# A change to a kernel

A Trainium2 kernel in Tile. Each change is traced through the code before it is run; then its result is given, and at the end why.

## The inputs

From the reference program:

~~~python
D_MODEL = 2048
BATCH = 1
SEQ = 256
DEPTH = 1
GRID_W = 64
CTX_LEN = 256
EPS = 1e-6
POOL_GROUPS = 4
POOL_WINDOWS = (2, 4, 8, 16)
POOL_W = D_MODEL // 2
POOL_GC = POOL_W // POOL_GROUPS
POOL_OUT = D_MODEL // POOL_GROUPS
FOUR_GROUPS = 4
FOUR_W = D_MODEL // 2
FOUR_GC = FOUR_W // FOUR_GROUPS
D_SSD = D_MODEL
HEAD_DIM = 64
SSD_HEADS = D_SSD // HEAD_DIM
SSD_GROUPS = 4
HEADS_PER_GROUP = SSD_HEADS // SSD_GROUPS
D_STATE = 128
CONV_W = 5
CHUNK = 128
D_FF = ((8 * D_MODEL // 3 + 255) // 256) * 256
XBC = D_SSD + 2 * SSD_GROUPS * D_STATE
SSD_IN = XBC + 2 * SSD_HEADS
Z_OFF = SSD_IN
POOL_OFF = Z_OFF + D_SSD
FOUR_OFF = POOL_OFF + POOL_W
GATE_OFF = FOUR_OFF + FOUR_W
N_IN = GATE_OFF + 3 * D_MODEL
kernel_name = "hybrid_pool_fourier_ssd_prefix_dit"
_drawn_inputs = setup_inputs
def setup_inputs(seed: int = 0) -> dict:
    key = jax.random.key(seed)
    ks = jax.random.split(key, 26)
    f32 = jnp.float32
    nrm = lambda k, shape, s: jax.random.normal(k, shape, f32) * s
    dt0 = jnp.exp(jax.random.uniform(ks[12], (DEPTH, 2, SSD_HEADS), f32, math.log(1e-3), math.log(1e-1)))
    return {
        "x": nrm(ks[0], (BATCH, SEQ, D_MODEL), 1.0),
        "c": nrm(ks[1], (BATCH, D_MODEL), 1.0),
        "ctx": nrm(ks[2], (BATCH, CTX_LEN, D_MODEL), 1.0),
        "c_ctx": nrm(ks[3], (D_MODEL,), 1.0),
        "w_ada": nrm(ks[4], (DEPTH, D_MODEL, 6 * D_MODEL), 0.5 * D_MODEL ** -0.5),
        "b_ada": nrm(ks[5], (DEPTH, 6 * D_MODEL), 0.01),
        "norm_mix_w": 1.0 + nrm(ks[6], (DEPTH, D_MODEL), 0.05),
        "norm_ffn_w": 1.0 + nrm(ks[7], (DEPTH, D_MODEL), 0.05),
        "w_in": nrm(ks[8], (DEPTH, D_MODEL, N_IN), D_MODEL ** -0.5),
        "conv_w": nrm(ks[9], (DEPTH, CONV_W, XBC), CONV_W ** -0.5),
        "conv_b": nrm(ks[10], (DEPTH, XBC), 0.01),
        "a_log": jnp.log(jax.random.uniform(ks[11], (DEPTH, 2, SSD_HEADS), f32, 1.0, 16.0)),
        "dt_bias": dt0 + jnp.log(-jnp.expm1(-dt0)),
        "d_skip": 1.0 + nrm(ks[13], (DEPTH, SSD_HEADS), 0.1),
        "ssd_norm_w": 1.0 + nrm(ks[14], (DEPTH, D_SSD), 0.05),
        "w_ssd_out": nrm(ks[15], (DEPTH, D_SSD, D_MODEL), D_SSD ** -0.5),
        "w_pool": nrm(ks[16], (DEPTH, POOL_GROUPS, POOL_GC, POOL_OUT), POOL_GC ** -0.5),
        "pool_scale": 1.0 + nrm(ks[17], (DEPTH, D_MODEL), 0.05),
        "w_fourier": nrm(ks[18], (DEPTH, FOUR_W, D_MODEL), FOUR_W ** -0.5),
        "w_out": nrm(ks[19], (DEPTH, D_MODEL, D_MODEL), D_MODEL ** -0.5),
        "w_ffn_gate": nrm(ks[20], (DEPTH, D_MODEL, D_FF), D_MODEL ** -0.5),
        "w_ffn_up": nrm(ks[21], (DEPTH, D_MODEL, D_FF), D_MODEL ** -0.5),
        "w_ffn_down": nrm(ks[22], (DEPTH, D_FF, D_MODEL), D_FF ** -0.5),
        "final_norm_w": 1.0 + nrm(ks[23], (D_MODEL,), 0.05),
    }
def setup_inputs(seed=0):
    import zlib
    import numpy as np
    out = dict(_drawn_inputs(seed))
    spreads = {}
    factors = {'ctx': 5.477,
     'c_ctx': 5.234,
     'b_ada': 4.558,
     'norm_mix_w': 3.438,
     'norm_ffn_w': 3.723,
     'conv_b': 59.61,
     'd_skip': 200.0,
     'ssd_norm_w': 23.834,
     'pool_scale': 6.794}
    for name, (base, spread) in spreads.items():
        noise = np.random.default_rng([zlib.crc32(name.encode()), seed]).standard_normal(out[name].shape)
        drawn = base * np.exp(spread * noise) if base else spread * noise
        out[name] = __import__('jax').numpy.asarray(drawn.astype(out[name].dtype))
    for name, factor in factors.items():
        out[name] = (out[name] * factor).astype(out[name].dtype)
    return out
~~~

## The kernel

This version passes the check below. Parts that the changes do not touch are left out, as marked.

~~~python
from contextlib import ExitStack
import numpy as np
import concourse.bacc as bacc
import concourse.bass as bass
import concourse.tile as tile
from concourse import mybir
from concourse._compat import with_exitstack
from concourse.bass_utils import run_bass_kernel_spmd
F32 = mybir.dt.float32
F32R = mybir.dt.float32r
AF = mybir.ActivationFunctionType
ALU = mybir.AluOpType
P = 128
D = 2048
KT = D // P
# ... lines 16 to 21 left out
HD = 64
XBC = 3072
B_OFF = 2048
C_OFF = 2560
# ... lines 26 to 32 left out
CH = 512
# ... lines 34 to 53 left out
CC_ID = 640
CC_SEL = 768
CC_N = 770
CONV_AT = {2: 43, 3: 50}
LEAD, RAWS, PARTS = 2, 5, 3
HS, QS = 28, 17
APART, APART2 = 3, 3
# ... lines 61 to 67 stand in the diff
    nc = tc.nc
    x, cx = io["x"], io["ctx"]
    w_ada, w_in = io["w_ada"], io["w_in"]
    V, S, T = nc.vector, nc.scalar, nc.tensor
    def pool(name, bufs, **kw):
        return ctx.enter_context(tc.tile_pool(name=name, bufs=bufs, **kw))
    cst = pool("cst", 1)
# ... lines 75 to 87 left out
    def Q(shape, dt=F32, nme="q"):
        return qp.tile(shape, dt, tag="Q", name=nm(nme))
    def acc(shape=(P, CH)):
        return psp.tile(list(shape), F32, tag="acc", name=nm("acc"))
    def aux(shape=(P, CH)):
        return psp.tile(list(shape), F32, tag="aux", name=nm("aux"))
# ... lines 94 to 96 left out
    def split(hi, lo, src):
        S.copy(hi, src)
        V.tensor_tensor(lo, src, hi.bitcast(F32), ALU.subtract)
    def rows(w, k0, nk, c0, n):
        return w[k0 * P : (k0 + nk) * P, c0 : c0 + n].rearrange("(k p) n -> p k n", p=P)
    def mm3(out, ah, al, bh, bl, first, last):
        T.matmul(out, ah, bh, start=first, stop=False)
        T.matmul(out, ah, bl, start=False, stop=False)
        T.matmul(out, al, bh, start=False, stop=last)
    stages = []
    at = {"load": 0, "split": 0, "run": 0}
    beside = []
    ended = set()
    def load_upto(k):
        while at["load"] < min(k, len(stages)):
            st = stages[at["load"]]
            at["load"] += 1
            if st.src is not None:
                st.raw = wp.tile([P, 2, st.n], F32, tag="raw", name=nm("raw"), bufs=RAWS)
                load(st.raw, st.src)
            for unit in st.extra:
                unit.raw = wp.tile([P, 2 * CH], F32, tag="raw", name=nm("araw"), bufs=RAWS)
                load(unit.raw, unit.src)
    def split_upto(k):
        while at["split"] < min(k, len(stages)):
            st = stages[at["split"]]
            at["split"] += 1
            if st.src is not None:
                if st.held:
                    hi, lo = H([P, 2, st.n], F32R, nme="hhi"), H([P, 2, st.n], F32R, nme="hlo")
                else:
                    hi = wp.tile([P, 2, st.n], F32R, tag="hi", name=nm("whi"), bufs=PARTS)
                    lo = wp.tile([P, 2, st.n], F32R, tag="lo", name=nm("wlo"), bufs=PARTS)
                split(hi, lo, st.raw)
                st.parts = (hi, lo)
            for unit in st.extra:
                credit[0] -= 1.2
                unit.run()
    def spawn(key, gen, front=False):
        beside.insert(0, (key, gen)) if front else beside.append((key, gen))
    def step(entry):
        try:
            return next(entry[1]) or 0.0
        except StopIteration:
            ended.add(entry[0])
            beside.remove(entry)
            return 0.0
    def need(*keys):
        for key in keys:
            while key not in ended:
                credit[0] -= abs(step(next(e for e in beside if e[0] == key)))
    credit = [0.0]
    def side(room):
        credit[0] = min(credit[0] + room, 3.0)
        for entry in list(beside):
            while credit[0] > 0.2 and entry in beside:
                cost = step(entry)
                credit[0] -= abs(cost)
                if cost >= 0:
                    break
    def stream():
# ... lines 158 to 165 stand in the diff
            if again is not None:
                for _ in again:
                    side(st.room)
            if st.room:
                side(st.room)
            for f in st.after:
                f()
            at["run"] += 1
    def add(src, n, mm, **kw):
        stages.append(Stage(src, n, mm, **kw))
        return stages[-1]
# ... lines 177 to 188 left out
    for t in range(4):
        src = (x if t < 2 else cx)[(t % 2) * P : (t % 2 + 1) * P, :]
        halves = [H([P, 1024], nme="xt") for _ in range(2)]
        for i, h in enumerate(halves):
            load(h, src[:, i * 1024 : (i + 1) * 1024])
        tok.append(halves)
        if t == 0:
            load(cc, io["cc"])
    S.activation(C([P, 1], nme="pre"), eps, AF.Tanh)
    sil = C([P, 32], nme="sil")
    th = C([P, 32], nme="th")
    S.activation(th, pp[:, PP_C : PP_C + 32], AF.Tanh, scale=0.5)
    V.scalar_tensor_tensor(sil, th, 1.0, pp[:, PP_C : PP_C + 32], ALU.add, ALU.mult)
    V.tensor_scalar(sil, sil, 0.5, None, ALU.mult)
    stat = Q([P, KT, 32], nme="stat")
# ... lines 204 to 218 left out
    def scale_rows(t):
# ... lines 220 to 225 left out
        S.activation(r, r, AF.Sqrt, bias=eps, scale=1.0 / D)
# ... lines 227 to 229 left out
    def turn_in(t):
        for i in range(4):
            v = tok[t][i // 2][:, (i % 2) * CH : (i % 2 + 1) * CH]
            ps = aux([P, 2, 2, P])
            for k in range(4):
                T.transpose(ps[:, k // 2, k % 2, :], v[:, k * P : (k + 1) * P], ID)
# ... lines 236 to 251 left out
    def ada_tile(j, i):
        if j >= 8:
            return
        if i == 0:
            aps[j] = aux()
        p = i % 4
        o = slice(i // 4 * 256, (i // 4 + 1) * 256)
        for k in range(4):
            T.matmul(aps[j][32 * k : 32 * k + 32, o], stat[:, 4 * p + k, :], raws[j, i][:, k, :],
                     start=p == 0, stop=p == 3)
        if i == 7:
            aps[j, "sb"] = Q([P, CH], nme="adasb")
            S.copy(aps[j, "sb"], aps[j])
    def ada_sums(j):
        if j >= 8:
            return
        for i in range(4):
            T.matmul(aps[j][:, 2 * i : 2 * i + 2], aps[j, "sb"][:, i * P : (i + 1) * P], SEL, start=True, stop=True)
    def modulate(j):
        if j >= 8:
            return
        k2 = slice(2 * j, 2 * j + 2)
        def col(o):
            return pp[:, o + 2 * j : o + 2 * j + 2].unsqueeze(2).to_broadcast([P, 2, 2])
# ... lines 276 to 281 left out
        for k in range(2):
            kt = 2 * j + k
            for s in range(2):
                v = xnT[j][:, k, s * 256 : (s + 1) * 256]
                V.tensor_scalar(v, v, Am[:, kt, s : s + 1], Sm[:, kt, s : s + 1], ALU.mult, ALU.add)
            S.copy(hh[j][:, k, :], xnT[j][:, k, :])
            yield
        for k in range(2):
            V.tensor_tensor(hl[j][:, k, :], xnT[j][:, k, :], hh[j][:, k, :].bitcast(F32), ALU.subtract)
# ... lines 291 to 303 left out
    def feature(ps, parts, j, o, first, last):
        hi, lo = parts
        for k in range(2):
            mm3(ps, hi[:, k, o : o + P], lo[:, k, o : o + P], hh[j][:, k, :], hl[j][:, k, :],
# ... lines 308 to 316 left out
    def stage_x0(j):
        def mm(parts):
# ... lines 319 to 332 left out
            for k in range(2):
                kt = 2 * j + k
# ... lines 335 to 341 left out
    b_acc.extend(acc() for _ in range(4))
# ... lines 343 to 364 left out
    Af = C([P, KT], nme="Af")
    Sf = C([P, KT], nme="Sf")
    gm = [None] * 4
    gf = [None] * 4
    SH_F, SC_F, G_M, G_F = 6144, 8192, 4096, 10240
    class Ada:
        held = []
# ... lines 372 to 375 left out
        def run(self):
            kt = self.kt
            if kt == 0:
                Ada.held[:] = [wp.tile([P, 2 * CH], F32, tag="adacc", name=nm("adacc"), bufs=1)]
# ... lines 380 to 394 left out
        for i, (hi, lo) in enumerate(parts):
# ... lines 396 to 432 left out
    def plan_ada(units, a, b):
        at_ = [k for k in range(a, b) if stages[k].src is not None]
        for i, u in enumerate(units):
            stages[at_[i * len(at_) // len(units)]].extra.append(Ada(*u))
# ... lines 437 to 439 left out
        S.activation(o, src, AF.Identity, bias=cwh[:, 120 + ct : 121 + ct], scale=w[2])
# ... lines 441 to 451 left out
    def both(a, b):
        live = [a, b]
        while live:
            cost = 0.0
# ... lines 456 to 462 left out
    def cs(ap):
        return ap[0:64, :]
    ddt = C([P, 4, P], nme="ddt")
    dah = C([P, 2, 64], F32R, nme="dah")
# ... lines 467 to 470 left out
    def decays():
        dd, v, e, z = (Q([P, CH], nme="dt") for _ in range(4))
        p_, z2 = dd, e
# ... lines 474 to 477 left out
        S.activation(cs(e), cs(z), AF.Exp, scale=-1.0)
# ... lines 479 to 486 left out
        V.tensor_scalar(cs(p_), cs(z2), 1.0 / 15, None, ALU.mult)
        yield -1.6
        for i, n in enumerate((13, 11, 9, 7, 5, 3)):
            V.scalar_tensor_tensor(cs(p_), cs(p_), 1.0 / n, cs(z2), ALU.add, ALU.mult)
            yield -0.6
        V.scalar_tensor_tensor(cs(p_), cs(p_), 1.0, cs(z), ALU.add, ALU.mult)
        V.tensor_scalar(cs(v), cs(v), 0.0, None, ALU.max)
        V.scalar_tensor_tensor(dd[0:64, :], cs(p_), 2.0, cs(v), ALU.mult, ALU.add)
# ... lines 495 to 497 left out
        ps = aux()
        for t in range(4):
            T.transpose(ps[:, t * P : (t + 1) * P], dd[:, t * P : (t + 1) * P], ID)
        yield 0.0
        S.copy(ddt.rearrange("p a b -> p (a b)"), ps)
        split(dah, dal, ddt[:, 0:2, 64:128])
        yield 0.3
        def daf(t):
            return ddt[:, t, 64:96]
        def dab(t):
            return ddt[:, t, 96:128]
        ps = aux([P, 12, 32])
# ... lines 510 to 516 left out
        for i, terms in enumerate(sums):
            for q, (m, r) in enumerate(terms):
                T.matmul(ps[:, i, :], m, r, start=q == 0, stop=q == len(terms) - 1)
        yield 0.0
        S.activation(ex, ps, AF.Exp)
        yield 0.0
        V.tensor_tensor(wl[:, 0, :], ddt[:, 0, 0:32], ex[:, 4, :], ALU.mult)
        V.tensor_tensor(wl[:, 1, :], ddt[:, 1, 32:64], ex[:, 5, :], ALU.mult)
        V.tensor_tensor(wc[:, 0], ddt[:, 2:4, 0:32], ex[:, 6:8, :], ALU.mult)
        V.tensor_tensor(wc[:, 1], ddt[:, 2:4, 32:64], ex[:, 8:10, :], ALU.mult)
# ... lines 527 to 534 left out
    def conv_x(g):
        while at["run"] < CONV_AT.get(g, 0):
# ... lines 537 to 540 left out
    def bh(ap, n):
        return ap.unsqueeze(2).to_broadcast([P, ap.shape[1], n])
    def v8(ap):
        return ap.rearrange("p (h d) -> p h d", d=HD)
    y = [None] * 4
    def ssd(g):
        xs = xs_of[g]
        hs = slice(8 * g, 8 * g + 8)
        Bl = BT[g // 2][:, g % 2, 0]
        Cg = CT[0][:, g, :]
        btk = Q([P, 4, P], nme="btk")
        def turn_x(t):
            ps = aux()
            for ct in range(4):
                T.transpose(ps[:, ct * P : (ct + 1) * P], xs[ct // 2][:, ct % 2, t // 2, (t % 2) * P : (t % 2 + 1) * P], ID)
            return ps
        ps = aux()
        for t in range(4):
            T.transpose(ps[:, t * P : (t + 1) * P], BT[g // 2][:, g % 2, t // 2, (t % 2) * P : (t % 2 + 1) * P], ID)
# ... lines 560 to 563 left out
        for t in (2, 3):
            for d in range(2):
                xc[d][t - 2] = Q([P, CH], nme="xc")
                V.tensor_tensor(v8(xc[d][t - 2]), v8(px), bh(wc[:, d, t - 2, hs], HD), ALU.mult)
# ... lines 568 to 570 left out
        st = H([P, 2, CH], nme="st")
        st2 = H([P, 2, CH], nme="st2")
        xl = H([P, 2, CH], nme="xl")
        xwl = [None, None]
        pst = []
        for d in range(2):
            ps = aux()
            for t in range(2):
                T.matmul(ps, btk[:, 2 + t, :], xc[d][t], start=t == 0, stop=t == 1)
            pst.append(ps)
        yield 0.0
        for d in range(2):
            S.copy(st[:, d, :], pst[d])
        px = turn_x(0)
        yield 0.0
        for t in range(2):
            S.copy(xl[:, t, :], px)
            xwl[t] = Q([P, CH], nme="xwl")
            V.tensor_tensor(v8(xwl[t]), v8(px), bh(wl[:, t, hs], HD), ALU.mult)
            if t == 0:
                px = turn_x(1)
            V.tensor_tensor(v8(st2[:, t, :]), v8(st[:, t, :]), bh(ex[:, 10 + t, hs], HD), ALU.mult)
            yield 1.2
        pst = []
        for d in range(2):
            ps = aux()
            T.matmul(ps, btk[:, d, :], xwl[d], start=True, stop=True)
            pst.append(ps)
        pcb = aux([P, 2, P])
        for t in range(2):
            T.matmul(pcb[:, t, :], Bl[:, t * P : (t + 1) * P], Cg[:, t * P : (t + 1) * P], start=True, stop=True)
# ... lines 602 to 605 left out
        cbf = Q([P, 2, P], nme="cbf")
        cbb = Q([P, 2, P], nme="cbb")
        V.tensor_tensor(cbf, pcb, LE.unsqueeze(1).to_broadcast([P, 2, P]), ALU.mult)
        V.tensor_tensor(cbb, pcb, GE.unsqueeze(1).to_broadcast([P, 2, P]), ALU.mult)
        y[g] = H([P, 2, CH], nme="y")
        def cross(t):
            pf = aux()
            T.matmul(pf, Cg[:, t * P : (t + 1) * P], (st if t == 0 else st2)[:, 0, :], start=True, stop=True)
            pb = aux()
            T.matmul(pb, Cg[:, t * P : (t + 1) * P], (st2 if t == 0 else st)[:, 1, :], start=True, stop=True)
# ... lines 616 to 618 left out
        for t in range(2):
            pf, pb = pfb
            V.tensor_tensor(v8(y[g][:, t, :]), v8(pf), bh(ex[:, t, hs], HD), ALU.mult)
            tmp = Q([P, CH], nme="yo")
            V.tensor_tensor(v8(tmp), v8(pb), bh(ex[:, 2 + t, hs], HD), ALU.mult)
            if t == 0:
                pfb = cross(1)
            yield 1.2
            V.tensor_tensor(y[g][:, t, :], y[g][:, t, :], tmp, ALU.add)
        yield 0.6
# ... lines 629 to 682 stand in the diff
        return lh[kt // 4][:, kt % 4, s], ll[kt // 4][:, kt % 4, s]
    def pair_op(ph, pl):
        def op(kt, t):
            s = slice(t * P, (t + 1) * P)
            return ph[kt // 4][:, kt % 4, s], pl[kt // 4][:, kt % 4, s]
        return op
    def mm_pair(ps, op, p, parts, ts, first, last):
        hi, lo = parts
        for t in ts:
            for k in range(2):
                ah, al = op(2 * p + k, t)
                mm3(ps[t], ah, al, hi[:, k, :], lo[:, k, :], first and k == 0, last and k == 1)
    def tokens(w, k0, nk, c0, op, done, first=None):
        ps = []
        n = nk // 2
        for p in range(n):
            def mm(parts, p=p):
                if p == 0:
                    ps.extend((acc(), acc()))
                mm_pair(ps, op, p, parts, range(2), p == 0, p == n - 1)
            st = add(rows(w, k0 + 2 * p, 2, c0, CH), CH, mm, first=first if p == 0 else None)
        st.after.append(lambda: done(ps))
    def phase_c():
        cacc, cin = [], []
        def done():
            CT.append(H([P, 4, 256], nme="CT"))
# ... lines 709 to 712 left out
            spawn("cC", run())
        for b in range(8):
            def mm(parts, b=b):
                hi, lo = parts
                if b == 0:
                    cacc.extend(acc([P, 2, 256]) for _ in range(2))
                for ct in range(4):
                    out = cacc[ct // 2][:, ct % 2]
                    for k in range(2):
                        kt = 2 * b + k
                        c_ = slice(ct * P, (ct + 1) * P)
                        T.matmul(out, hi[:, k, c_], hh[b][:, k, 0:256],
                                 start=kt == 0 and ct % 2 == 0, stop=False, skip_group_check=True)
                        T.matmul(out, hi[:, k, c_], hl[b][:, k, 0:256],
                                 start=False, stop=False, skip_group_check=True)
                        T.matmul(out, lo[:, k, c_], hh[b][:, k, 0:256],
                                 start=False, stop=kt == KT - 1 and ct % 2 == 1, skip_group_check=True)
                    if b == 7 and ct % 2:
                        if ct == 1:
                            cin.append(H([P, 4, 256], nme="cin"))
                        S.copy(cin[0][:, ct - 1 : ct + 1, :], cacc[ct // 2])
            st = add(rows(w_in, 2 * b, 2, C_OFF, CH), CH, mm, room=1.6)
        st.after.append(done)
    def phase_x(g):
        xacc = []
        def done():
            spawn(f"x{g}", conv_x(g))
        for b in range(8):
            def mm(parts, b=b):
                if b == 0:
                    xacc.extend(acc() for _ in range(4))
                for ct in range(4):
                    feature(xacc[ct], parts, b, ct * P, b == 0, b == 7)
                    if b == 7:
                        x_sum[g, ct] = Q([P, 2, 256], nme="xin")
# ... lines 748 to 750 left out
                if g == 3:
                    if b % 2 == 0:
                        lh.append(H([P, 4, 256], F32R, nme="lh"))
                        ll.append(H([P, 4, 256], F32R, nme="ll"))
                    k2 = slice(2 * (b % 2), 2 * (b % 2) + 2)
                    S.copy(lh[-1][:, k2, :], hh[b][:, :, 0:256].bitcast(F32))
                    S.copy(ll[-1][:, k2, :], hl[b][:, :, 0:256].bitcast(F32))
            st = add(rows(w_in, 2 * b, 2, g * CH, CH), CH, mm, room=2.0)
        st.after.append(done)
    zss = C([P, 8], nme="zss")
    def phase_z(g):
        def gated(ps):
            zz = H([P, 2, CH], nme="zz")
            ths = []
            for t in range(2):
                ths.append(Q([P, CH], nme="zt"))
                S.activation(ths[t], ps[t], AF.Tanh, scale=0.5)
# ... lines 768 to 771 left out
            while f"s{g}" not in ended:
# ... lines 773 to 776 left out
            for t in range(2):
                junk = Q([P, CH], nme="junk")
                S.activation(junk, y[g][:, t, :], AF.Square, accum_out=zss[:, 2 * g + t : 2 * g + t + 1])
            yield 0.0
        tokens(w_in, 0, KT, Z_OFF + g * CH, h_op, lambda ps: spawn(f"z{g}", gated(ps), True))
    dh, dl = [None] * 2, [None] * 2
    ptabs = {}
    def phase_u(c):
        def first():
            ptabs[c] = H([P, 2, 2, 256], nme="t")
            load(ptabs[c], io["ptab"][:, 2 * c : 2 * c + 2])
        def pooled(ps):
# ... lines 789 to 794 left out
            for i in range(2):
                ps = aux([P, 2, 256])
                for k in range(2):
                    for t in range(2):
                        cc_ = 2 * i + k
                        T.matmul(ps[:, k, :], uu[:, t, cc_ * P : (cc_ + 1) * P], ptabs[c][:, i, t, :],
# ... lines 801 to 804 left out
        tokens(w_in, 0, KT, POOL_OFF + c * CH, h_op, lambda ps: spawn(f"P{c}", pooled(ps), True), first)
    merged = [None] * 4
    gates = {}
    def phase_gate(i, n):
        def sig(ps):
            gates[i, n] = []
            for t in range(2):
                g = Q([P, CH], nme="gt")
                S.activation(g, ps[t], AF.Tanh, scale=0.5)
                gates[i, n].append(g)
            yield 0.0
        tokens(w_in, 0, KT, GATE_OFF + i * D + n * CH, h_op, lambda ps: spawn(f"g{i}{n}", sig(ps), True))
    def merge(i, n, scale=None):
        def run(ps):
            need(f"g{i}{n}")
            gt = gates[i, n]
            new = merged[n] is None
            if new:
                merged[n] = H([P, 2, CH], nme="mg")
            for t in range(2):
                m = merged[n][:, t, :]
                o = m if new and scale is None else gt[t]
                V.scalar_tensor_tensor(o, gt[t], 1.0, ps[t], ALU.add, ALU.mult)
                if scale is not None:
                    V.tensor_tensor(m if new else o, o, scale[0], ALU.mult)
# ... lines 830 to 832 left out
        def done(ps):
            spawn(f"m{i}{n}", run(ps), True)
        return done
    def phase_p(n):
        psc = []
        def first():
            need(f"P{n // 2}")
            psc.append(Q([P, CH], nme="psc"))
            load(psc[0], io["pool_scale"][n * CH : (n + 1) * CH].partition_broadcast(P))
        def op(kt, t):
            s = slice(t * P, (t + 1) * P)
            return dh[n // 2][:, 2 * (n % 2) + kt, s], dl[n // 2][:, 2 * (n % 2) + kt, s]
        phase_gate(0, n)
        tokens(io["w_pool"][n], 0, 2, 0, op, merge(0, n, psc), first)
    tabs = []
    fh, fl = [None] * 2, [None] * 2
    def phase_F(c):
        def first():
# ... lines 851 to 854 left out
        def turned(ps):
# ... lines 856 to 862 left out
            for gi in range(2):
                pq = Q([P, 2, 256], nme="pq")
                ps = aux([P, 2, 256])
                for k in range(2):
                    for t in range(2):
                        ck = 2 * gi + k
                        T.matmul(ps[:, k, :], u[:, t, ck * P : (ck + 1) * P], t1[:, t, :], start=t == 0, stop=t == 1)
# ... lines 870 to 872 left out
                f = Q([P, 2, 256], nme="f")
                pcs = []
                for o in range(2):
                    pc = aux()
                    for k in range(2):
                        T.matmul(pc[:, 0:129], t2[:, k, 0, o * P : (o + 1) * P], pq[:, k, 0:129], start=k == 0, stop=k == 1)
                    for k in range(2):
                        T.matmul(pc[:, 129:256], t2[:, k, 1, o * P : (o + 1) * P], pq[:, k, 129:256], start=k == 0, stop=k == 1)
                    pcs.append(pc)
                yield 0.0
                sqs = []
                for o in range(2):
                    sqs.append(Q([P, 256], nme="sq"))
# ... lines 886 to 888 left out
                for o in range(2):
                    V.tensor_tensor(f[:, o, 1:128], pcs[o][:, 1:128], sqs[o][:, 0:127], ALU.subtract)
                    V.tensor_tensor(f[:, o, 255:128:-1], pcs[o][:, 1:128], sqs[o][:, 0:127], ALU.add)
                yield 0.9
                split(fh[c][:, 2 * gi : 2 * gi + 2, :], fl[c][:, 2 * gi : 2 * gi + 2, :], f)
                yield 0.6
        tokens(w_in, 0, KT, FOUR_OFF + c * CH, h_op, lambda ps: spawn(f"F{c}", turned(ps), True), first)
    def phase_f(n):
        phase_gate(1, n)
# ... lines 898 to 903 stand in the diff
        yield 0.2
        for g in range(4):
            for t in range(2):
                V.tensor_scalar(y[g][:, t, :], y[g][:, t, :], zss[:, 2 * g + t : 2 * g + t + 1], None, ALU.mult)
            yh.append(H([P, 4, 256], F32R, nme="yh"))
            yl.append(H([P, 4, 256], F32R, nme="yl"))
            yield 0.8
            pss = []
            for i in range(2):
                ps = aux([P, 2, 256])
                for k in range(2):
                    c = 2 * i + k
                    for t in range(2):
                        T.transpose(ps[:, k, t * P : (t + 1) * P], y[g][:, t, c * P : (c + 1) * P], ID)
                pss.append(ps)
            yield 0.0
            for i in range(2):
                for k in range(2):
                    c = 2 * i + k
                    w = pp[:, PP_SN + 4 * g + c : PP_SN + 4 * g + c + 1]
                    S.activation(yh[g][:, c, :], pss[i][:, k, :], AF.Copy, scale=w)
                    V.scalar_tensor_tensor(yl[g][:, c, :], pss[i][:, k, :], w, yh[g][:, c, :].bitcast(F32),
                                           ALU.mult, ALU.subtract)
                yield 0.8
    def phase_q(n):
        def first():
            need("Y")
        phase_gate(2, n)
        tokens(io["w_ssd_out"], 0, KT, n * CH, pair_op(yh, yl), merge(2, n), first)
# ... lines 933 to 949 stand in the diff
    h2l = [None] * 4
    xrs = {}
    def preload_sqrt(dep):
        j = C([P, 1], nme="pre")
        S.activation(j, dep, AF.Sqrt)
    def rstd(ss, n):
        r = C([P, n], nme="r")
        V.tensor_reduce(r, ss, mybir.AxisListType.X, ALU.add)
        S.activation(r, r, AF.Sqrt, bias=eps, scale=1.0 / D)
        V.reciprocal(r, r)
        return r
    def residual(n, t, ps):
# ... lines 962 to 964 left out
        junk = Q([P, CH], nme="junk")
        S.activation(junk, xo[:, t, :], AF.Square, accum_out=xss[:, t, n : n + 1])
    def norm_ffn(t):
# ... lines 968 to 970 left out
        dg = Q([P, P], nme="dg")
        V.tensor_scalar(dg, ID, r, None, ALU.mult)
        if t == 0:
            for n in range(4):
                h2h[n], h2l[n] = H([P, 4, 256], F32R, nme="h2h"), H([P, 4, 256], F32R, nme="h2l")
        def turn(n):
            ps = aux([P, 4, P])
            hf = Q([P, 4, P], nme="h2")
            for c in range(4):
# ... lines 980 to 986 stand in the diff
    op_m, op_h2 = pair_op(mh, ml), pair_op(h2h, h2l)
    pg0 = []
    def ask_x(n):
        xrs[n] = H([P, 2, CH], nme="xr")
        load(xrs[n], x[:, n * CH : (n + 1) * CH].rearrange("(t p) n -> p t n", p=P))
        x1[n] = H([P, 2, CH], nme="x1")
    def phase_o(n):
        def first():
            need("M0", "M1", "M2")
            ask_x(n)
        def run(ps):
            need(*ada_keys(G_M)[n // 2 : n // 2 + 1])
# ... lines 999 to 1001 left out
        if n < 3:
            tokens(io["w_out"], 0, KT, n * CH, op_m, lambda ps: spawn(f"o{n}", run(ps), True), first)
            if n == 0:
                stages[-2].first = lambda: need("M3")
            return
        ps = []
        turns = {}
        n_o = 8 - APART
        held = []
        def mm_both(p):
            def mm(parts):
                if p == 0:
                    ps.extend((acc(), acc()))
                mm_pair(ps, op_m, p, parts, range(2), p == 0, False)
            return mm
        def mm_first(p):
            def mm(parts):
                held.append(parts)
                mm_pair(ps, op_m, p, parts, (0,), False, p == 7)
                if p == 7:
                    need("o0", "o1", "o2", *ada_keys(G_M, SC_F, SH_F))
# ... lines 1023 to 1025 left out
        def mm_second(parts):
            for p in range(n_o, 8):
                mm_pair(ps, op_m, p, held[p - n_o], (1,), False, p == 7)
# ... lines 1029 to 1034 left out
        def mm_gate0(p):
            def mm(parts):
                if p == 0:
                    pg0.extend((acc(), acc()))
                held2.append(parts)
# ... lines 1040 to 1048 left out
            for i in range(APART2 + 1, 4):
                turns[1](i)
        def mm_gate(p):
            def mm(parts):
                mm_pair(pg0, op_h2, p, parts, range(2), False, p == 7)
            return mm
        for p in range(n_o):
# ... lines 1056 to 1061 stand in the diff
        add(None, 0, mm_gate1, room=0)
        for p in range(APART2, 8):
            st = add(rows(io["w_ffn_gate"], 2 * p, 2, 0, CH), CH, mm_gate(p))
        st.after.append(lambda: spawn("a0", silu(0, pg0), True))
    ah, al = [None] * NFC, [None] * NFC
    sg = {}
    def silu(n, ps):
        sg[n] = []
        for t in range(2):
            s = Q([P, CH], nme="sg")
            S.activation(s, ps[t], AF.Tanh, scale=0.5)
            sg[n].append(s)
# ... lines 1074 to 1077 left out
    def glu(n, ps):
        need(f"a{n}")
# ... lines 1080 to 1084 left out
        pss = []
        for i in range(2):
            ps = aux([P, 2, 256])
            for k in range(2):
                c = 2 * i + k
                for t in range(2):
                    T.transpose(ps[:, k, t * P : (t + 1) * P], a[t][:, c * P : (c + 1) * P], ID)
            pss.append(ps)
        yield 0.0
        for i in range(2):
            s2 = slice(2 * i, 2 * i + 2)
            S.activation(h[:, s2, :], pss[i], AF.Copy, scale=0.5)
            V.scalar_tensor_tensor(l[:, s2, :], pss[i], 0.5, h[:, s2, :].bitcast(F32), ALU.mult, ALU.subtract)
            yield 0.6
        ah[n], al[n] = h, l
    def phase_gate_up(n):
        if n > 0:
# ... lines 1102 to 1107 stand in the diff
        V.tensor_tensor(x1[n][:, t, :], x1[n][:, t, :], tmp, ALU.add)
    def phase_down(n0, n1):
        def op(kt, t):
            s = slice(t * P, (t + 1) * P)
            return ah[n0 + kt // 4][:, kt % 4, s], al[n0 + kt // 4][:, kt % 4, s]
        def done(n):
            def run(ps):
# ... lines 1115 to 1117 left out
            return lambda ps: spawn(f"d{n0}{n}", run(ps), True)
        def first():
            need(*(f"b{i}" for i in range(n0, n1)))
            if n0 == 0:
                need(*ada_keys(G_F))
        for n in range(4):
            tokens(io["w_ffn_down"], 4 * n0, 4 * (n1 - n0), n * CH, op, done(n), first if n == 0 else None)
    def last_rows():
        pieces, fw, xo, ps = [], [], [], {}
        def first():
            need("b10")
            for i in range(2):
                f = H([P, 2, CH], nme="t")
                load(f.rearrange("p a b -> p (a b)"), io["final_norm_w"][i * 1024 : (i + 1) * 1024].partition_broadcast(P))
# ... lines 1132 to 1148 stand in the diff
            if i == 0:
                if t + n == 0:
                    preload_sqrt(oss[:, 0, 0:1])
                if n < 2:
                    if t == 0:
                        xo.append(H([P, 2, CH], nme="xo"))
                    V.tensor_tensor(xo[n][:, t, :], x1[n][:, t, :], fw[n // 2][:, n % 2, :], ALU.mult)
        def finish(t):
            r = rstd(oss[:, t, :], 1)
            for n in range(4):
                v = (xo + x1[2:])[n][:, t, :]
                if n < 2:
                    S.activation(v, v, AF.Copy, scale=r)
                else:
                    V.scalar_tensor_tensor(v, v, r, fw[1][:, n % 2, :], ALU.mult, ALU.mult)
                nc.sync.dma_start(io["out"][t * P : (t + 1) * P, n * CH : (n + 1) * CH], v)
        def spans(n):
            return enumerate((slice(0, CH),) if n < 3 else (slice(0, 256), slice(256, CH)))
# ... lines 1167 to 1188 stand in the diff
                yield 0.0
            yield from ssd(g)
            ended.add(f"s{g}")
    def begin():
        def run():
            for key, gen in (("dt", decays()), ("cB", conv_b()), ("x0", conv_x(0))):
                yield from gen
                ended.add(key)
        spawn("begin", run())
        spawn("ssd", all_ssd(), True)
    stages[15].after.append(begin)
# ... lines 1200 to 1203 left out
    s_u = len(stages)
# ... lines 1205 to 1207 left out
        phase_p(2 * c + 1)
    phase_z(0)
    phase_z(1)
    phase_F(0)
    phase_F(1)
    phase_z(2)
    phase_z(3)
# ... lines 1215 to 1230 stand in the diff
    s_o = len(stages)
    for n in range(4):
        phase_o(n)
    s_g = len(stages)
    done_ = 0
    for a, b in ((0, 4), (4, 8), (8, 10)):
        while done_ < b + 1:
            phase_gate_up(done_)
            done_ += 1
        if a == 0:
            s_d = len(stages)
# ... lines 1242 to 1249 stand in the diff
    stream()
    for e in list(beside):
        need(e[0])
def _shape_tables():
    k = np.arange(P)
    le = (k[:, None] <= k[None, :]).astype(np.float32)
    ge = (k[:, None] >= k[None, :]).astype(np.float32)
# ... lines 1257 to 1267 left out
    for w in POOL_WINDOWS:
        m = np.kron(box(SEQ // GRID_W, w), box(GRID_W, w)) - np.eye(SEQ)
        tabs.append(m.T.reshape(2, P, SEQ).transpose(1, 0, 2))
# ... lines 1271 to 1276 left out
def kernel(x, c, ctx, c_ctx, w_ada, b_ada, norm_mix_w, norm_ffn_w, w_in, conv_w, conv_b, a_log, dt_bias, d_skip,
# ... lines 1278 to 1281 left out
    def col(a):
        return arr(a).reshape(-1, P).T
# ... lines 1284 to 1287 left out
    pp = np.concatenate([
        col(c), col(c_ctx), col(norm_mix_w), col(norm_ffn_w), col(b[0]), col(b[1]), col(b[3]), col(b[4]),
        cw, col(conv_b), col(np.repeat(arr(d_skip).reshape(-1), HD)), col(ssd_norm_w), col64(dt_bias), col64(a_log),
# ... lines 1291 to 1314 left out
    io = {n: nc.dram_tensor(n, a.shape, F32, kind="ExternalInput").ap() for n, a in arrays.items()}
    io["out"] = nc.dram_tensor("out", (SEQ, D), F32, kind="ExternalOutput").ap()
# ... lines 1317 to 1322 left out
~~~

## The check

Each version is built for the chip and then run in the instruction-level simulator with its race detector on. The run must end, and the outputs must be finite and agree with the reference within bounds. A version can fail by a data race, a semaphore race, a deadlock, NaN or inf, wrong values, a read of memory that it has not written, or a refusal by the build. The simulator fills memory that was never written with NaN and refuses most reads of bytes that still belong to an earlier tile. Tile gives a tile its slot at its first write; tiles of one tag take their slots in the order in which the code first writes them, while other ready work may be reordered; a deadlock over slots is found when the kernel is built.

## Change 1, to the kernel above

~~~diff
--- before.py
+++ after.py
@@ -61,7 +61,7 @@
 class Stage:
     def __init__(self, src, n, mm, first=None, room=1.45, held=False):
         self.src, self.n, self.mm, self.first, self.room, self.held = src, n, mm, first, room, held
-        self.after, self.extra = [], []
+        self.after, self.extra, self.lead = [], [], LEAD
         self.raw = self.parts = None
 @with_exitstack
 def hybrid_block(ctx: ExitStack, tc, io):
@@ -158,8 +158,8 @@
         while at["run"] < len(stages):
             i = at["run"]
             st = stages[i]
-            load_upto(i + LEAD + 4)
-            split_upto(i + LEAD + 1)
+            load_upto(i + st.lead + 4)
+            split_upto(i + st.lead + 1)
             if st.first:
                 st.first()
             again = st.mm(st.parts)
@@ -629,54 +629,81 @@
         def operands(b, t):
             h0 = 8 * g + 4 * b
             rhs = []
+            W = Q([P, 4, P], nme="W")
             for d, r in enumerate((LE, GE)):
                 for a in (dah, dal):
                     rh = Q([P, 4, P], F32R, nme="rh")
                     av = a[:, t, 32 * d + h0 : 32 * d + h0 + 4].bitcast(F32)
-                    for i in range(4):
-                        S.activation(rh[:, i, :], r, AF.Copy, scale=av[:, i : i + 1])
+                    if a is dah:
+                        for i in range(4):
+                            S.activation(rh[:, i, :], r, AF.Copy, scale=av[:, i : i + 1])
+                    else:
+                        V.tensor_tensor(rh, bh(av, P), r.unsqueeze(1).to_broadcast([P, 4, P]), ALU.mult)
                     rhs.append((gt_r if d == 0 else lt_r, rh))
-            return rhs
+            for i in range(4):
+                S.activation(W[:, i, :], cbf[:, t, :], AF.Copy, scale=ddt[:, t, h0 + i : h0 + i + 1])
+            return rhs, W
+        def head_sums(b, t, rhs, W):
+            h0 = 8 * g + 4 * b
+            seg = aux([P, 4, P])
+            for n, (m, rh) in enumerate(rhs):
+                T.matmul(seg, m, rh, start=n == 0, stop=n == 3)
+            for i in range(4):
+                V.scalar_tensor_tensor(W[:, i, :], cbb[:, t, :], ddt[:, t, 32 + h0 + i : 33 + h0 + i], W[:, i, :],
+                                       ALU.mult, ALU.add)
+            return seg
+        def scaled(seg, W):
+            E = Q([P, 4, P], nme="E")
+            S.activation(E, seg, AF.Exp)
+            V.tensor_tensor(W, W, E, ALU.mult)
         yps = [None, None]
-        for b in range(2):
-            h0 = 8 * g + 4 * b
-            yps[b] = aux([P, 2, 256])
-            for t in range(2):
-                rhs = operands(b, t)
-                W = Q([P, 4, P], nme="W")
-                for i in range(4):
-                    S.activation(W[:, i, :], cbf[:, t, :], AF.Copy, scale=ddt[:, t, h0 + i : h0 + i + 1])
-                yield 0.0
-                seg = aux([P, 4, P])
-                for n, (m, rh) in enumerate(rhs):
-                    T.matmul(seg, m, rh, start=n == 0, stop=n == 3)
-                for i in range(4):
-                    V.scalar_tensor_tensor(W[:, i, :], cbb[:, t, :], ddt[:, t, 32 + h0 + i : 33 + h0 + i], W[:, i, :],
-                                           ALU.mult, ALU.add)
-                yield 1.1
-                E = Q([P, 4, P], nme="E")
-                S.activation(E, seg, AF.Exp)
-                V.tensor_tensor(W, W, E, ALU.mult)
-                yield 0.6
-                for i in range(4):
-                    h = 4 * b + i
-                    T.matmul(yps[b][(h % 2) * 64 : (h % 2) * 64 + 64, i // 2, t * P : (t + 1) * P],
-                             xl[:, t, h * HD : (h + 1) * HD], W[:, i, :], start=True, stop=True)
-            yield 0.0
+        def products(b, t, W):
+            if t == 0:
+                yps[b] = aux([P, 2, 256])
+            for i in range(4):
+                h = 4 * b + i
+                T.matmul(yps[b][(h % 2) * 64 : (h % 2) * 64 + 64, i // 2, t * P : (t + 1) * P],
+                         xl[:, t, h * HD : (h + 1) * HD], W[:, i, :], start=True, stop=True)
+        def skip(b):
             yT = Q([P, 2, 256], nme="yT")
             for i in range(2):
                 ct = 4 * g + 2 * b + i
                 V.scalar_tensor_tensor(yT[:, i, :], xs[b][:, i, 0, :], pp[:, PP_DSK + ct : PP_DSK + ct + 1],
                                        yps[b][:, i, :], ALU.mult, ALU.add)
-            yield 0.8
+            return yT
+        def turned_y(yT):
             ps = aux([P, 2, 256])
             for t in range(2):
                 for i in range(2):
                     T.transpose(ps[:, t, i * P : (i + 1) * P], yT[:, i, t * P : (t + 1) * P], ID)
-            yield 0.0
+            return ps
+        def into_y(b, ps):
             yv = y[g][:, :, 256 * b : 256 * b + 256]
             V.tensor_tensor(yv, yv, ps, ALU.add)
-            yield 0.6
+        its = [(b, t) for b in range(2) for t in range(2)]
+        ops, segs, yTs, turned_ = {}, {}, {}, {}
+        for k in range(10):
+            cost = 0.0
+            if 3 <= k < 7:
+                products(*its[k - 3], ops[k - 3][1])
+            if 1 <= k < 5:
+                segs[k - 1] = head_sums(*its[k - 1], *ops[k - 1])
+                cost += 1.1
+            if k in (6, 8):
+                turned_[k] = turned_y(yTs[k])
+            if 2 <= k < 6:
+                scaled(segs[k - 2], ops[k - 2][1])
+                cost += 0.6
+            if k < 4:
+                ops[k] = operands(*its[k])
+                cost += 1.2
+            if k in (5, 7):
+                yTs[k + 1] = skip((k - 5) // 2)
+                cost += 0.8
+            if k in (7, 9):
+                into_y((k - 7) // 2, turned_[k - 1])
+                cost += 0.7
+            yield cost
     lh, ll = [], []
     def h_op(kt, t):
         s = slice(t * P, (t + 1) * P)
@@ -898,6 +925,8 @@
         tokens(io["w_fourier"], 0, 8, n * CH, pair_op(fh, fl), merge(1, n), lambda: need("F0", "F1"))
     yh, yl = [], []
     def norm_y():
+        while not {"ssd", "z0", "z1", "z2", "z3"} <= ended:
+            yield 0.0
         S.activation(zss, zss, AF.Sqrt, bias=eps4, scale=1.0 / CH)
         yield 0.0
         V.reciprocal(zss, zss)
@@ -933,17 +962,20 @@
     mh, ml = [None] * 4, [None] * 4
     def to_feature(n):
         mh[n], ml[n] = H([P, 4, 256], F32R, nme="fth"), H([P, 4, 256], F32R, nme="ftl")
+        pss = []
         for i in range(2):
             ps = aux([P, 2, 256])
             for k in range(2):
                 for t in range(2):
                     c = 2 * i + k
                     T.transpose(ps[:, k, t * P : (t + 1) * P], merged[n][:, t, c * P : (c + 1) * P], ID)
-            yield 0.0
+            pss.append(ps)
+        yield 0.0
+        for i in range(2):
             s2 = slice(2 * i, 2 * i + 2)
-            S.activation(mh[n][:, s2, :], ps, AF.Copy, scale=0.5)
-            V.scalar_tensor_tensor(ml[n][:, s2, :], ps, 0.5, mh[n][:, s2, :].bitcast(F32), ALU.mult, ALU.subtract)
-        yield 1.2
+            S.activation(mh[n][:, s2, :], pss[i], AF.Copy, scale=0.5)
+            V.scalar_tensor_tensor(ml[n][:, s2, :], pss[i], 0.5, mh[n][:, s2, :].bitcast(F32), ALU.mult, ALU.subtract)
+        yield 1.4
     x1 = [None] * 4
     xss = C([P, 2, 4], nme="xss")
     h2h = [None] * 4
@@ -980,7 +1012,7 @@
                 T.matmul(ps[:, c, :], x1[n][:, t, c * P : (c + 1) * P], dg, start=True, stop=True)
             for c in range(4):
                 kt = 4 * n + c
-                V.tensor_scalar(hf[:, c, :], ps[:, c, :], Af[:, kt : kt + 1], Sf[:, kt : kt + 1], ALU.mult, ALU.add)
+                S.activation(hf[:, c, :], ps[:, c, :], AF.Identity, bias=Sf[:, kt : kt + 1], scale=Af[:, kt : kt + 1])
             o = slice(t * P, (t + 1) * P)
             split(h2h[n][:, :, o], h2l[n][:, :, o], hf)
         return turn
@@ -1056,6 +1088,7 @@
             add(rows(io["w_out"], 2 * p, 2, 3 * CH, CH), CH, mm_both(p), first=(lambda: ask_x(3)) if p == 0 else None)
         for p in range(n_o, 8):
             add(rows(io["w_out"], 2 * p, 2, 3 * CH, CH), CH, mm_first(p), held=True, room=0)
+            stages[-1].lead = p - n_o + 3
         add(None, 0, mm_second, room=0)
         for p in range(APART2):
             add(rows(io["w_ffn_gate"], 2 * p, 2, 0, CH), CH, mm_gate0(p), room=0, held=p == 0)
@@ -1102,6 +1135,7 @@
             tokens(io["w_ffn_gate"], 0, KT, n * CH, op_h2, lambda ps: spawn(f"a{n}", silu(n, ps), True))
         tokens(io["w_ffn_up"], 0, KT, n * CH, op_h2, lambda ps: spawn(f"b{n}", glu(n, ps), True))
     oss = C([P, 2, 5], nme="oss")
+    V.memset(oss, 0.0)
     def add_down(ps, n, t):
         tmp = Q([P, CH], nme="dn")
         V.tensor_tensor(tmp, ps, gf[n][:, n % 2, :], ALU.mult)
@@ -1132,17 +1166,17 @@
                 fw.append(f)
         def block(t, n, i, cs, p):
             if p == 0:
-                ps[0] = acc((P, cs.stop - cs.start))
+                ps[t] = acc((P, cs.stop - cs.start))
             hi, lo = pieces[2 * n + p]
             op = pair_op(ah[10:11], al[10:11])
             for k in range(2):
                 kt = 2 * p + k
-                mm3(ps[0], *op(kt, t), hi[:, k, cs], lo[:, k, cs], kt == 0, kt == 3)
+                mm3(ps[t], *op(kt, t), hi[:, k, cs], lo[:, k, cs], kt == 0, kt == 3)
             if p == 0:
                 return
             v = x1[n][:, t, cs]
             tmp = Q([P, CH], nme="dn")
-            V.tensor_tensor(tmp[:, cs], ps[0], gf[n][:, n % 2, cs], ALU.mult)
+            V.tensor_tensor(tmp[:, cs], ps[t], gf[n][:, n % 2, cs], ALU.mult)
             V.tensor_tensor(v, v, tmp[:, cs], ALU.add)
             junk = Q([P, CH], nme="junk")
             S.activation(junk[:, cs], v, AF.Square, accum_out=oss[:, t, n + i : n + i + 1])
@@ -1167,22 +1201,21 @@
         def mm_piece(n, p):
             def mm(parts):
                 pieces.append(parts)
-                if n < 3:
-                    block(0, n, 0, slice(0, CH), p)
+                for t in range(2) if n < 2 else (0,):
+                    block(t, n, 0, slice(0, CH), p)
+                if n < 3 or p == 0:
                     return
-                if p == 0:
-                    return
-                for t in range(2):
-                    for m in range(4) if t else (3,):
-                        for i, cs in spans(m):
-                            for q in range(2):
-                                block(t, m, i, cs, q)
-                    finish(t)
+                finish(0)
+                for m in range(2, 4):
+                    for i, cs in spans(m):
+                        for q in range(2):
+                            block(1, m, i, cs, q)
+                finish(1)
             return mm
         for n in range(4):
             for p in range(2):
                 add(rows(io["w_ffn_down"], 40 + 2 * p, 2, n * CH, CH), CH, mm_piece(n, p),
-                    first=first if n + p == 0 else None, room=0.3, held=True)
+                    first=first if n + p == 0 else None, room=0.3 if n else 1.4, held=n > 1)
     def all_ssd():
         for g in range(4):
             while not {f"x{g}", "cB", "cC", "dt"} <= ended:
@@ -1215,16 +1248,15 @@
     s_f = len(stages)
     for n in range(4):
         phase_f(n)
-    def start_norm():
-        need("ssd", "z0", "z1", "z2", "z3")
-        spawn("Y", norm_y(), True)
     s_q = len(stages)
-    stages[s_q - 14].after.append(start_norm)
+    stages[s_q - 36].after.append(lambda: spawn("Y", norm_y(), True))
     for n in range(4):
         phase_q(n)
         def turn_m(n=n):
             def run():
-                need(f"m2{n}")
+                while f"m2{n}" not in ended:
+                    yield 0.0
+                yield 0.0
                 yield from to_feature(n)
             spawn(f"M{n}", run(), n == 3)
         stages[-1].after.append(turn_m)
@@ -1242,8 +1274,8 @@
         phase_down(a, b)
     last_rows()
     u_all = units_of(G_M, SC_F, SH_F)
-    plan_ada(u_all[:40], s_u, s_q)
-    plan_ada(u_all[40:], s_q, s_o + 10)
+    plan_ada(u_all[:32], s_u, s_q)
+    plan_ada(u_all[32:], s_q, s_o + 10)
     plan_ada(units_of(G_F), s_g + 2, s_d - 4)
     load_upto(6)
     split_upto(1)
~~~

### Trace

**Step 1. Hunks in order.**
1. `Stage` gains `lead`, default `LEAD` = 2.
2. `stream` uses `st.lead` in `load_upto` and `split_upto` (tags raw, hi, lo, H).
3. `ssd`: the per-head loop becomes a ten-step software pipeline (tags Q and aux). The `dal` products move from ScalarE to VectorE.
4. `norm_y` waits by yielding on five keys.
5. `to_feature` holds two aux tiles at once.
6. `turn`: scale and shift move to ScalarE.
7. `lead = p - n_o + 3` is set on the three `mm_first` stages.
8. `oss` is zeroed.
9. `block` keeps `ps[t]` instead of `ps[0]`.
10. `mm_piece`: both row halves are done for n < 2, and only n > 1 is held.
11. `Y` is spawned at `s_q - 36`; `turn_m` waits by yielding; the `Ada` units are divided at 32 instead of 40.

**Step 2. Lead.** `APART` is 3 and `n_o` is 5, so p = 5, 6, 7 get leads 3, 4, 5. Name the stages S0..S4 (`mm_both`), S5..S7 (held), S8 (no source), S9 (gate p=0, held), S10, S11, S12 (no source), S13 and on. At S4 the splits reach S6; at S5, S8; at S6, S10; at S7, S12. The tiles of tags hi and lo come in the order S2, S3, S4, S10, S11, S13. With `PARTS` = 3, S10 takes the slot of S2 and S11 that of S3, both already read by matmuls at S2 and S3.

Could S14 lock against S10, which may be read at S12? The S14 split waits for those reads, but they need no later hi or lo tile, so it is likely only a wait. Raw tiles are loaded and split in the same order, so five slots rotate. The held H tiles of S9 move one stage earlier and still precede h2h. No fault appears.

**Step 3. Pipeline indices.** `its` is (0,0), (0,1), (1,0), (1,1).
- k=0: `operands` 0.
- k=1: `head_sums` 0, `operands` 1.
- k=2: `head_sums` 1, `scaled` 0, `operands` 2.
- k=3: `products` 0 allocates `yps[0]`; `head_sums` 2, `scaled` 1, `operands` 3.
- k=4: `products` 1, `head_sums` 3, `scaled` 2.
- k=5: `products` 2 allocates `yps[1]`; `scaled` 3; `yTs[6] = skip(0)`.
- k=6: `products` 3; `turned_[6]`.
- k=7: `yTs[8] = skip(1)`; `into_y(0, turned_[6])`.
- k=8: `turned_[8]`. k=9: `into_y(1, turned_[8])`.

`yps[0]` is whole after k=4 and read at k=5. `yps[1]` is whole after k=6 and read at k=7. Every W is filled, summed, scaled and consumed in that order. The values agree with the removed loop.

**Step 4. The VectorE product.** `V.tensor_tensor(rh, bh(av, P), r.unsqueeze(1).to_broadcast([P, 4, P]), ALU.mult)`: `av` is [P,4], broadcast to [P,4,P], and `r` is broadcast over heads. `rh[:, i, :]` is `r * av[:, i]`, as ScalarE had it. The output is F32R, which `split` also writes from VectorE. `dal` is written by `split(dah, dal, ...)`, and `all_ssd` waits for "dt" before `ssd`.

**Step 5. aux and Q slots.** Can the pipeline lock? At most three aux tiles are open: `segs[1]`, `yps[0]`, `segs[2]` at k=3, or `yps[0]`, `segs[3]`, `yps[1]` at k=5. By data, freeing `yps[0]` needs W of items 0 and 1, hence `segs[0]` and `segs[1]`, both allocated earlier. Freeing `yps[1]` needs `segs[2]` and `segs[3]`, likewise earlier. So by data aux alone makes no cycle.

In Q, W0 waits for E0, a later Q tile. Up to E0 the new code can pin cbf, cbb, W0, W1 and eight rh, thirteen with E0, of `QS` = 17. The rh tiles go free after `head_sums`, which needs no later Q tile. The removed loop pinned about eight. Pressure from side generators adds to this: gates two per pair, `xin` four, F's pq, f and sq. By data alone, gates and `xin` need no later ssd tiles. With F's two `pc` open between k=2 and k=3, `segs[2]` waits for `segs[1]`, freed by E1, and at E1 cbf, cbb, W1, W2, the rh of item 2 and F's pq and f make about eleven. No cycle is found, though several generators are partly left out, so this remains the tightest count.

**Step 6. Waits that yield.** `need("Y")` steps only Y. If "ssd" or a z key is not ended, the new `yield 0.0` would spin for ever while the program is built. The removed `need("ssd", "z0", ...)` forced them. How many sides come before the call? Spawn is at `s_q - 36`, and the first `phase_q` token stage is at `s_q + 8`. From `s_u` there are 16 + 36 + 32 + 16 + 48 = 148 stages, plus eight.

Room is 1.45 each; `Ada` takes 32 × 1.2 = 38, leaving about 176. Pipeline cost per g is 4 × 2.9 + 2 × 1.5 = 14.6; with the earlier part roughly 23, so 92 for four. Merges, pools, Fourier and gates add perhaps 40 to 45. ssd takes one step per side, roughly 22 per g, so under a hundred, and starts before `s_u`. The margin is there, but not exact, since some yields are left out.

**Step 7. M keys.** The same question for `need("M0", "M1", "M2")` and M3. m20, m21 and m22 are spawned at least sixteen stages earlier. In the q range 64 units over 74 stages cost about 1.04 of 1.45 a stage, leaving some 6.6 per sixteen stages against a merge plus 1.4. `need("M3")` stands on the seventh `phase_o(0)` stage, after six sides, and m23 needs a few steps with up to 3.0 credit saved. That is enough unless a large forced cost makes credit negative just before.

**Step 8. `Ada` units.** Sixteen row blocks times two column halves give 32 units per offset, so `u_all[:32]` would be G_M whole, ready before `phase_o`. The rest fit one per stage before `s_o + 10`, earlier than `need(... SC_F, SH_F)` at S7 of `phase_o(3)`.

**Step 9. `last_rows`.** n=0 and 1: p=0 writes `ps[0]` and `ps[1]`, and p=1 finishes both and reads them. Unheld pieces are used only in their own stage. n=2 does t=0. n=3, p=0 opens t=0, p=1 closes it, then `finish(0)`. Row half 1 then does m = 2, 3 from pieces 4..7, which are held.

Column 4 of `oss[:, 0, :]` is now unwritten by any block, since t=0, n=3 uses one span; `V.memset(oss, 0.0)` closes the read in `rstd`. For t=1 all five columns are filled. `xo[n]` is appended at t=0 before t=1 uses it. Is x1[3] complete before its read? d83 is spawned before these stages, and its sides now have room 1.4 twice rather than 0.3. Two acc tiles open beside d83's two match the four that `phase_x` opens.

**Step 10. Remaining.** `to_feature` holds two aux tiles, as `glu` does. `turn` uses Identity from PSUM with per-partition bias and scale, which ScalarE takes. Neither changes values beyond rounding.

**Step 11. Weighing.** No certain fault was found. The riskiest new access by bytes is column 4 of `oss` for t=0, closed by the memset. Possible faults, in order: a hang in `need("Y")`, or a Q slot cycle in the deeper pipeline. Both budgets look sufficient, so a pass is forecast.

Verdict before the run: it passes the check (chance of passing: 75 in 100).

### Result

The version passed the check. It also gave the right result on a Trainium2 chip.

## Why change 1 passed

A near version read memory that it had not written, or went out of bounds:

~~~text
RuntimeError: Attempt to read data for sbuf tensor oss103_392 (id: 86) accessed memory that's partially uninitialized
~~~

From that version to this one:

~~~diff
--- before.py
+++ after.py
@@ -926,4 +926,6 @@
     yh, yl = [], []
     def norm_y():
+        while not {"ssd", "z0", "z1", "z2", "z3"} <= ended:
+            yield 0.0
         S.activation(zss, zss, AF.Sqrt, bias=eps4, scale=1.0 / CH)
         yield 0.0
@@ -1134,4 +1136,5 @@
         tokens(io["w_ffn_up"], 0, KT, n * CH, op_h2, lambda ps: spawn(f"b{n}", glu(n, ps), True))
     oss = C([P, 2, 5], nme="oss")
+    V.memset(oss, 0.0)
     def add_down(ps, n, t):
         tmp = Q([P, CH], nme="dn")
@@ -1246,9 +1249,6 @@
     for n in range(4):
         phase_f(n)
-    def start_norm():
-        need("ssd", "z0", "z1", "z2", "z3")
-        spawn("Y", norm_y(), True)
     s_q = len(stages)
-    stages[s_q - 14].after.append(start_norm)
+    stages[s_q - 36].after.append(lambda: spawn("Y", norm_y(), True))
     for n in range(4):
         phase_q(n)
~~~

The easiest place to break is the row-sum buffer `oss`. In `mm_piece`, row half t=0 now handles n = 3 with `block(t, n, 0, slice(0, CH), p)`, so i is 0 and `accum_out=oss[:, t, n + i : n + i + 1]` fills columns 0 to 3 only. The removed loop went through `spans(m)` for m = 3 with i = 0 and 1, which filled columns 3 and 4. Column 4 of `oss[:, 0, :]` therefore has no block writer, yet `finish(0)` calls `rstd(oss[:, t, :], 1)`, whose `V.tensor_reduce(r, ss, ...)` sums all five columns.

`V.memset(oss, 0.0)` writes that column first, and a zero adds nothing to the sum. Row half t=1 fills all five columns, since m = 3 still takes both spans.

The near version lacks the memset, and its message, "sbuf tensor oss103_392 ... partially uninitialized", names the same buffer. It names no instruction; the reduction is the likely reader, since the four other columns are written. The deciding rule is the simulator's refusal of a read of unwritten memory, shown by the message.

The trace in hindsight. Step 9 decided it: it found column 4 of `oss[:, 0, :]` without a block writer and closed it with `V.memset(oss, 0.0)`, which the near version's message confirms. The recounts hold: 148 stages from 16 + 36 + 32 + 16 + 48, pipeline cost 14.6 per group, thirteen Q tiles up to E0, 64 units over 74 stages.

Steps 5 to 8 rested partly on left-out lines: yields, the `Ada` body and the unit list were estimated. The pass settles their open doubts for this schedule: `need("Y")` and the M keys do not spin, and no slot cycle in Q or aux stops the build.

To carry over. When a change gives one row half fewer column blocks, list which columns of the accumulator buffer each half still writes, and check that any column the later reduction reads but no block fills is set to the neutral value first.
